# A change to a kernel

A Trainium2 kernel in raw Bass. Each change is traced through the code before it is run; then its result is given, and at the end why.

## The inputs

From the reference program:

~~~python
D_MODEL = 1024
BATCH = 1
SEQ = 512
DEPTH = 2
HEAD_DIM = 64
BLOCK = 128
EPS = 1e-6
NEG = -1e30
A_HEADS = 8
A_KV_HEADS = 2
IDX_HEADS = 8
IDX_DIM = 64
TOPK_MAX = 256
LRU_WIDTH = 512
LRU_BLOCKS = 8
CONV_WIDTH = 4
LRU_C = 8.0
C_HEADS = 8
Q_LORA = 256
KV_LORA = 128
QK_NOPE = 64
QK_ROPE = 32
V_DIM = 64
ROPE_THETA = 10000.0
D_HEADS = 8
D_KV_HEADS = 2
WINDOW = 128
N_BRANCH = 4
BRANCH_WIDTH = 512
N_ALIBI = A_HEADS + D_HEADS
D_FF = 2816
IN_SPLITS = (A_HEADS * HEAD_DIM, A_KV_HEADS * HEAD_DIM, A_KV_HEADS * HEAD_DIM,
             IDX_HEADS * IDX_DIM, IDX_DIM, IDX_HEADS,
             LRU_WIDTH, LRU_WIDTH,
             Q_LORA, KV_LORA + QK_ROPE,
             D_HEADS * HEAD_DIM, D_KV_HEADS * HEAD_DIM, D_KV_HEADS * HEAD_DIM,
             N_BRANCH * D_MODEL)
IN_WIDTH = sum(IN_SPLITS)
kernel_name = "hybrid_gated_dsa_rglru_mla_swa_macaron"
gather_rows = jax.vmap(lambda rows, idx: rows[idx])
~~~

The reference program's inputs, by name, type and shape:

~~~text
x: float32 [1, 512, 1024]
c: float32 [1, 1024]
w_ada: float32 [2, 1024, 9216]
b_ada: float32 [2, 9216]
norm_g: float32 [2, 6, 1024]
ffn1_w_in: float32 [2, 1024, 5632]
ffn1_w_out: float32 [2, 2816, 1024]
w_in: float32 [2, 1024, 7656]
conv_w: float32 [2, 4, 512]
conv_b: float32 [2, 512]
lru_wa: float32 [2, 8, 64, 64]
lru_ba: float32 [2, 512]
lru_wx: float32 [2, 8, 64, 64]
lru_bx: float32 [2, 512]
lru_lambda: float32 [2, 512]
mla_g_q: float32 [2, 256]
mla_g_kv: float32 [2, 128]
mla_w_uq: float32 [2, 256, 768]
mla_w_ukv: float32 [2, 128, 1024]
swa_sinks: float32 [2, 8]
w_branch: float32 [2, 4, 512, 1024]
w_out: float32 [2, 1024, 1024]
ffn2_w_in: float32 [2, 1024, 5632]
ffn2_w_out: float32 [2, 2816, 1024]
~~~

## The kernel

This version passes the check below. Parts that the changes do not touch are left out, as marked.

~~~python
from contextlib import ExitStack
import numpy as np
import concourse.bass as bass
from concourse import mybir
F32 = mybir.dt.float32
F32R = mybir.dt.float32r
ALU = mybir.AluOpType
ACT = mybir.ActivationFunctionType
AX_X = mybir.AxisListType.X
P = 128
DEPTH, D, T, FF = 2, 1024, 512, 2816
KD = D // P
TB = T // P
FT = FF // P
HEADS, HD = 8, 64
# ... lines 16 to 26 left out
RING, LEAD = 4, 3
# ... lines 28 to 36 left out
TR_LAG, PV_LAG = 3, 4
# ... lines 38 to 43 left out
PV_HEADS = 4
PARTS = 4
def mixer_schedule():
# ... lines 47 to 74 left out
    fill = list(quarters([("in", "dk", 0), ("in", "dv", 0)]))
    for n in range(HEADS * (TB - 1)):
        yield ("index", n // HEADS + 1, n % HEADS)
        if n % 3 == 2:
            yield fill.pop(0)
# ... lines 80 to 82 left out
    first = list(quarters([("in", "dq", j) for j in range(4)] + [("in", "aq", j) for j in range(4)] +
# ... lines 84 to 86 left out
    yield from attention([(0, STEPS + 2, [*first[:2], ("vtok", "D"), *first[2:]]),
# ... lines 88 to 90 left out
    fill = list(merge("A"))
    yield ("conv", 0)
    for j in range(LRU_T + 1):
        if j > 0:
            yield ("gelu", j - 1)
        yield fill.pop(0)
        if j < LRU_T:
            yield ("lru", j)
            if j < 3:
                yield ("conv", j + 1)
                yield fill.pop(0)
    yield ("sqrt",)
    for j in range(LRU_T):
        yield ("scan", j)
        yield fill.pop(0)
    yield from fill
# ... lines 107 to 117 left out
MIX_UNITS = [it for it in MIXER if it[0] in UNIT_KINDS]
U_BANK = {it: c for c, it in enumerate(it for it in MIXER if it[0] in ("in", "gate"))}
VTOK_BANK = {"D": 7, "A": U_BANK[("gate", "C", 1)] % 2}
V_BANK, _d = {}, 0
for _it in MIXER:
    if _it[0] == "branch":
        V_BANK[("proj", _it[1], 2 * _it[2])] = _d
        V_BANK[("proj", _it[1], 2 * _it[2] + 1)] = _d + 1
        _d += 2
V_USES = _d
HALF_OF = {it: i for i, it in enumerate(it for it in MIX_UNITS if it[0] == "branch" and it in PARTED)}
FFN_UNITS = 2 * FT + FT
U_FFN = (0, FFN_UNITS + len(MIX_UNITS))
U_MIX = FFN_UNITS
UNITS = 2 * FFN_UNITS + len(MIX_UNITS)
U_OF = {it: U_MIX + i for i, it in enumerate(MIX_UNITS)}
# ... lines 134 to 140 stand in the diff
def ada_chunks(l, f):
    return ADA_FFN[f] - (2 if f == 1 and l == DEPTH - 1 else 0)
def ends(l, n):
    return l == DEPTH - 1 and n == 2
class Signal:
    def __init__(self, sem, per_layer, start=0):
        self.sem, self.per_layer, self.start = sem, per_layer, start
    def at(self, l, n):
        return l * self.per_layer + (self.start + n)
def trunk_kernel(nc, stream, ada, ada0, pars, par0, cvec, ccol, consts, mixc, lruw, x_in, out):
    with ExitStack() as ctx:
        base = 16512
        marks = {}
        def at(name, shape, dt, where):
            return nc.alloc_sbuf_tensor_at(name, shape, dt, offset=base + where)
        K = 1024
        x = at("x", [P, TB, D], F32, 0)
        hH = at("h_high", [P, KD, T], F32R, 16 * K)
        hL = at("h_low", [P, KD, T], F32R, 32 * K)
        xn = at("x_norm", [P, KD, T], F32, 32 * K)
        raw = at("w_raw", [P, RING, 1024], F32, 48 * K)
# ... lines 162 to 178 left out
        c_row = at("c_row", [P, D], F32, M0 + 64 * K)
# ... lines 180 to 252 left out
        ident = tiny("ident", P)
# ... lines 254 to 279 left out
        bank = [ctx.enter_context(nc.psum_tensor(f"bank{i}", [P, T], F32)) for i in range(8)]
        def sig(name, per_layer, start=0):
            return Signal(ctx.enter_context(nc.semaphore(name)), per_layer, start)
        raw_full = [sig(f"raw_full{i}", 0) for i in range(RING)]
        hi_ready = [sig(f"hi_ready{i}", 0) for i in range(RING)]
        lo_ready = [sig(f"lo_ready{i}", 0, 1) for i in range(RING)]
        unit_done = [sig(f"unit_done{i}", 0, 1) for i in range(RING)]
# ... lines 287 to 394 left out
        def lead_of(l, u):
            l, u = (l + 1, u - UNITS) if u >= UNITS else (l, u)
            for name, u0 in (("ffn1", U_FFN[0]), ("mixer", U_MIX), ("ffn2", U_FFN[1])):
                if u0 <= u < u0 + LEAD and (l > 0 or name != "ffn1"):
                    return name, u - u0
            return None
        def weights(l, u):
            at_lead = lead_of(l, u)
            if at_lead:
                return leadH[at_lead[0]][at_lead[1]], leadL[at_lead[0]][at_lead[1]]
            slot = use_of(l, u)[0]
            return wH[:, slot], wL[:, slot]
        def split_high(eng, l, u, i=0):
            slot, n = use_of(l, u)
            eng.wait_ge(raw_full[slot].sem, raw_full[slot].at(0, 16 * (n + i + 1)))
            if lead_of(l, u) is None:
                eng.wait_ge(unit_done[slot].sem, unit_done[slot].at(0, n + i))
            eng.activation(weights(l, u)[0][:, :], raw[:, slot], ACT.Copy).then_inc(hi_ready[slot].sem, 1)
        def split_low(eng, l, u, i=0):
            slot, n = use_of(l, u)
            eng.wait_ge(hi_ready[slot].sem, hi_ready[slot].at(0, n + i + 1))
            high, low = weights(l, u)
            eng.tensor_tensor(low[:, :], raw[:, slot], high[:, :].bitcast(F32), ALU.subtract
                              ).then_inc(lo_ready[slot].sem, 1)
        def unit_ready(eng, l, u, i=0):
            slot, n = use_of(l, u)
            eng.wait_ge(lo_ready[slot].sem, lo_ready[slot].at(0, n + i + 1))
            return slot
        def wait_unit(eng, l, u, i=0):
            slot, n = use_of(l, u)
            eng.wait_ge(unit_done[slot].sem, unit_done[slot].at(0, n + i + 1))
        def product(eng, o, w, col, rows, rhs_h, rhs_l, first, last):
            a, b = w[0][rows, col:col + P], w[1][rows, col:col + P]
            eng.matmul(o, a, rhs_h, start=first, stop=False)
            eng.matmul(o, a, rhs_l, start=False, stop=False)
            return eng.matmul(o, b, rhs_h, start=False, stop=last)
        def token_product(eng, o, w, kt, lhs_h, lhs_l, first, last):
            a, b = w[0][:, kt * T:(kt + 1) * T], w[1][:, kt * T:(kt + 1) * T]
            eng.matmul(o, lhs_h, a, start=first, stop=False)
# ... lines 434 to 437 left out
        def h_at(n):
            return 2 * KD * (n + 1) + (CN if n >= 1 else 0)
        H_C = 2 * KD * 2
        def wait_y(eng, l, n, tb, u_last):
            if tb < TB - 1:
                eng.wait_ge(y_done.sem, y_done.at(l, (TB - 1) * n + tb + 1))
            else:
                wait_unit(eng, l, u_last)
        block = ctx.enter_context(nc.Block())
        @block.sync
        def _(sp):
            sp.dma_start(c_row[:, :], cvec.partition_broadcast(P)).then_inc(consts_in.sem, 16)
            sp.dma_start(parv[:, 0:3 * KD], par0).then_inc(consts_in.sem, 16)
            sp.dma_start(skt[:, 0:KD], ccol).then_inc(consts_in.sem, 16)
            sp.dma_start(ident[:, :], consts[:, 0:P]).then_inc(consts_in.sem, 16)
            for tb in range(TB):
# ... lines 454 to 463 stand in the diff
                slot, n = use_of(l, u)
                if l * UNITS + u >= DEPTH * UNITS:
                    return
                sp.wait_ge(lo_ready[slot].sem, lo_ready[slot].at(0, n + i))
                src = stream[bass.ds(l * UNITS + u + RING * i, 1)]
                sp.dma_start(raw[:, slot], src.rearrange("a p n -> p (a n)")).then_inc(raw_full[slot].sem, 16)
            def load_ada(s, src, l, n):
                sp.wait_ge(ada_used.sem, ada_used.at(l, n + s - 1))
                sp.dma_start(ada_raw[:, s % 2], src.rearrange("a b p n -> p (a b n)")).then_inc(
                    ada_full[s % 2].sem, 16)
            sp.wait_ge(silu_ready.sem, 1)
            sp.dma_start(silu_dram, silu_start[0:1, :]).then_inc(silu_saved.sem, 16)
            sp.wait_ge(silu_saved.sem, 16)
            def save_gain(l, n):
                sp.wait_ge(gain_vec.sem, gain_vec.at(l, n + 1))
                sp.dma_start(gain_dram.rearrange("a (k p) -> p (a k)", p=P), vecC[:, :],
                             allow_slow_non_contiguous=True).then_inc(gain_saved.sem, 16)
            def load_gain(l, n):
                sp.wait_ge(gain_saved.sem, gain_saved.at(l, 16 * (n + 1)))
                sp.dma_start(gain[:, :], gain_dram.partition_broadcast(P)).then_inc(gain_ready.sem, 16)
            def swap_queries(l, u):
                sp.wait_ge(q_raw_ready.sem, q_raw_ready.at(l, u + 1))
                half = ROPE // 2
                for i in range(8):
                    sp.dma_start(q_swap[half * i:half * i + half, :], q_raw[half * (i ^ 1):half * (i ^ 1) + half, :]
                                 ).then_inc(q_swapped.sem, 16)
            def load_silu(l, f):
                sp.wait_ge(ada_free.sem, ada_free.at(l, f + 1))
                sp.dma_start(silu_c[:, :], silu_dram.partition_broadcast(P)).then_inc(silu_in.sem, 16)
# ... lines 493 to 500 left out
            for l in range(DEPTH):
                for f in range(2):
                    opened = LEAD if l == 0 and f == 0 else 0
# ... lines 504 to 508 left out
                    with sp.Fori(1 if opened else 0, ada_chunks(l, f)) as i:
                        load_chunk(l, f, i)
                    with sp.Fori(2 * ada_chunks(l, f), FT // 2) as i:
                        for j in range(4):
                            load_unit(l, U_FFN[f] + j + RING, i)
                    for v in range(FT):
# ... lines 515 to 517 left out
                        if v == LEAD + 1:
                            save_gain(l, 2 * f)
                        if v == LEAD + 3:
                            load_gain(l, 2 * f)
                    if f == 0:
                        wait_unit(sp, l, U_FFN[0] + FFN_UNITS - 1)
                        sp.dma_start(mixcs[:, :], mixc).then_inc(mixc_in.sem, 16)
                        for it in MIX_UNITS:
                            load_unit(l, U_OF[it] + RING)
                            if U_OF[it] == U_OF[("in", "misc", 0)] + LEAD:
                                sp.wait_ge(u_evicted.sem, u_evicted.at(l, U_BANK[("in", "misc", 0)] + 1))
                                sp.dma_start(k_swap[64:80, :], misc[80:96, :]).then_inc(k_swapped.sem, 16)
                                sp.dma_start(k_swap[80:96, :], misc[64:80, :]).then_inc(k_swapped.sem, 16)
                            for u in range(2):
                                if U_OF[it] == U_OF[("uq", u)] + LEAD:
                                    swap_queries(l, u)
                            if U_OF[it] == U_OF[("gate", "B", 0)] + LEAD + 1:
                                save_gain(l, 1)
                            if U_OF[it] == U_OF[("gate", "B", 0)] + LEAD + 3:
                                load_gain(l, 1)
                            if it == ("in", "rg", 0):
                                sp.wait_ge(pv_done.sem, pv_done.at(l, NS // PV_HEADS))
                                sp.dma_start(lru_w[:, :, :], lruw[bass.ds(l, 1)].rearrange("a p t n -> p (a t) n")
                                             ).then_inc(lru_in.sem, 16)
            for i in range(2 * TB):
                tb, half = i // 2, slice(T * (i % 2), T * (i % 2) + T)
                sp.wait_ge(x_ready.sem, x_ready.at(DEPTH - 1, 2 * TB * 2 + i + 1))
                sp.dma_start(out[:, tb, half], x[:, tb, half]).then_inc(stored.sem, 16)
            sp.wait_ge(stored.sem, 16 * 2 * TB)
# ... lines 547 to 561 left out
        for heads in (transposed_at(at_st) for at_st in range(NS + 4)):
            for g in heads[:1]:
                br = keys(g)[0]
                free = [(pt_user.get(where, -1), i) for i, where in enumerate(PT_AT[br])]
# ... lines 566 to 596 left out
        def _(pool):
# ... lines 598 to 600 left out
            def rstd(l, n, tb):
                c = slice(tb, tb + 1)
                pool.wait_ge(msx_ready.sem, msx_ready.at(l, TB * n + tb + 1))
                pool.tensor_tensor(rsx[:, c], msx[:, c], mhalf[:, 0:1], ALU.pow).then_inc(rsx_ready.sem, 1)
            def closing(l, n):
                for tb in range(TB):
                    c = slice(tb, tb + 1)
# ... lines 608 to 619 left out
            for l in range(DEPTH):
                for f in range(2):
                    def turn(i):
                        for pp in range(2):
                            pool.wait_ge(ffn_hi.sem, ffn_hi.at(l, f * FT + 2 * i + pp + 1))
                            m = bass.ds(2 * i + pp, 1)
                            pool.tensor_tensor(fL[:, m, :], act[:, pp:pp + 1, :], fH[:, m, :].bitcast(F32),
                                               ALU.subtract).then_inc(ffn_lo.sem, 1)
                    with pool.Fori(0, FT // 2) as i:
                        turn(i)
# ... lines 630 to 637 left out
        def bank_of(it):
            return bank[{"ckv": 2, "misc": 3}.get(it[1], U_BANK[it] % 2)]
# ... lines 640 to 651 left out
        def scalar_mixer(s, l, split_high, squares_0):
            for it in MIXER:
                kind = it[0]
                opens = it in MIXER[:LEAD + 1]
                if kind in UNIT_KINDS and not opens:
                    split_high(s, l, U_OF[it] + LEAD)
                if kind == "in":
                    name, j = it[1], it[2]
                    if name == "cq":
                        evict(s, l, it, latent[:, j])
                        if j == 1:
                            split_high(s, l, U_OF[it] + LEAD)
                    elif name == "ckv":
                        evict(s, l, it, latent[:, 2])
                    elif name == "misc":
# ... lines 667 to 669 left out
                        split_high(s, l, U_OF[it] + LEAD - 1)
                        split_high(s, l, U_OF[it] + LEAD)
# ... lines 672 to 699 left out
                elif kind == "gate":
# ... lines 701 to 703 left out
                    use = V_BANK.get(("proj", n, m - 2)) if m >= 2 else None
# ... lines 705 to 752 left out
                elif kind == "att":
                    st = it[1]
                    blk = y_block(st)
                    if blk is not None:
                        s.wait_ge(pv_done.sem, pv_done.at(l, HEADS * (blk + 1) // PV_HEADS))
                        cols = slice(blk % TB * P, (blk % TB + 1) * P)
# ... lines 759 to 817 left out
        def _(s):
# ... lines 819 to 859 left out
            def high(l, n, pair, j):
                mine = scaled_on_vector(pair, j)
                so_far = [scaled_on_vector(p, i) for p in range(2) for i in range(KD)][:KD * pair + j + 1].count(mine)
# ... lines 863 to 869 left out
                s.activation(hH[:, j, 2 * P * pair:2 * P * (pair + 1)], src, ACT.Copy).then_inc(hh_ready.sem, 1)
# ... lines 871 to 877 left out
            def opening(l, n, u_first):
# ... lines 879 to 897 left out
                split_high(s, l, u_first + LEAD)
# ... lines 899 to 903 left out
            s.activation(silu_start[:, :], c_row[:, :], ACT.Tanh, scale=0.5).then_inc(c_tanh.sem, 1)
# ... lines 905 to 907 left out
                    s.drain()
                s.activation(junk[:, :, :].rearrange("p a n -> p (a n)"), x[:, tb], ACT.Square,
                             accum_out=sx[:, tb:tb + 1]).then_inc(start_sq.sem, 1)
            s.wait_ge(start_rs.sem, 1)
            for tb in range(2):
                s.activation(x_start[:, tb], x[:, tb], ACT.Copy, scale=rsx[:, tb:tb + 1]).then_inc(start_xn[0].sem, 1)
            split_high(s, 0, 0)
            for j in range(KD):
                s.wait_ge(start_tr.sem, j + 1)
                s.wait_ge(start_vec.sem, j + 1)
                if j >= 2:
                    s.wait_ge(start_h.sem, j - 1)
                s.activation(tu[:, j % 2], bank[4 + j % 4][:, :], ACT.Identity, scale=vecA[:, j:j + 1],
                             bias=mod[:, 7 * KD + j:7 * KD + j + 1]).then_inc(start_hu.sem, 1)
                s.wait_ge(start_hu.sem, j + 1)
                s.activation(hH[:, j], tu[:, j % 2], ACT.Copy).then_inc(start_hh.sem, 1)
# ... lines 924 to 930 stand in the diff
                for f in range(2):
                    u0 = U_FFN[f]
                    def turn(i, first=False):
                        for pp in range(2):
# ... lines 935 to 945 stand in the diff
                    turn(0, True)
                    with s.Fori(1, FT // 2) as i:
                        turn(i)
                    if f == 0:
                        s.wait_ge(sp_in.sem, sp_in.at(l, 1))
                        s.activation(lt[1][:, :], lt[0][:, :], ACT.Exp, scale=-1.0).then_inc(sp_exp.sem, 1)
                    n = 2 * f
                    for q in range(FT - LEAD if ends(l, n) else FT):
                        split_high(s, l, u0 + 2 * FT + q + LEAD)
                        if q == FT // 2:
                            squares_0(l, n, u0 + 2 * FT + FT // 2 - 1)
                    closing(l, n, u0 + FFN_UNITS - 1)
                    if f == 0:
                        opening(l, 0, U_MIX)
                        scalar_mixer(s, l, split_high, squares_0)
                        closing(l, 1, U_OF[("out", KD - 1)])
# ... lines 962 to 994 left out
        def vector_mixer(v, l, diagonal, normalise, gain_build, gains_0):
            kept = None
            for it in MIXER:
                kind = it[0]
                if kind in UNIT_KINDS and kept is not None:
                    split_low(v, l, kept)
                    kept = None
                if it in PARTED:
                    kept = U_OF[it] + LEAD
                elif kind in UNIT_KINDS and it != MIXER[0]:
                    split_low(v, l, U_OF[it] + LEAD)
# ... lines 1006 to 1076 left out
                elif kind == "att":
                    vector_attention(v, l, it[1])
                    if kept is not None:
                        split_low(v, l, kept)
# ... lines 1081 to 1157 left out
        def vector_attention(v, l, st):
# ... lines 1159 to 1161 left out
            for g in ahead:
# ... lines 1163 to 1185 left out
                first = nsink[:, h:h + 1] if br == "D" else 3e38
# ... lines 1187 to 1190 left out
                v.tensor_tensor_reduce(s_sb[:, g % S_SLOTS, 0:w], scores_of(g), bias, 1.0, first, ALU.add,
# ... lines 1192 to 1194 left out
        def y_low(v, l, st):
            blk = y_block(st)
            if blk is not None:
                v.wait_ge(yhi_ready.sem, yhi_ready.at(l, blk + 1))
                cols = slice(blk % TB * P, (blk % TB + 1) * P)
# ... lines 1200 to 1203 left out
        def _(v):
            def diagonal(dst, col):
                return v.tensor_tensor(dst, ident[:, None, :].broadcast_to([P, TB, P]),
# ... lines 1207 to 1249 left out
            def mean_x(l, n, tb):
                c = slice(tb, tb + 1)
# ... lines 1252 to 1256 left out
            def mean_y(l, n, tb):
                c = slice(tb, tb + 1)
# ... lines 1259 to 1263 left out
            def update_x(l, n, tb):
                c = slice(tb, tb + 1)
# ... lines 1266 to 1286 left out
            def low(l, n, pair, j):
                cols = slice(2 * P * pair, 2 * P * (pair + 1))
                v.wait_ge(hh_ready.sem, hh_ready.at(l, h_at(n) + KD * pair + j + 1))
                v.tensor_tensor(hL[:, j, cols], (hu if scaled_on_vector(pair, j) else hu_act)[:, j % 2],
                                hH[:, j, cols].bitcast(F32), ALU.subtract).then_inc(h_ready.sem, 1)
# ... lines 1292 to 1297 left out
            def opening(l, n, u_first):
# ... lines 1299 to 1324 left out
                split_low(v, l, u_first + LEAD)
# ... lines 1326 to 1344 left out
            v.wait_ge(c_tanh.sem, 2)
            v.scalar_tensor_tensor(silu_start[:, :], silu_start[:, :], 1.0, c_row[:, :], ALU.add, ALU.mult)
            v.drain()
            v.tensor_scalar(silu_start[:, :], silu_start[:, :], 0.5, None, ALU.mult).then_inc(silu_ready.sem, 1)
            v.drain()
            v.wait_ge(start_sq.sem, TB)
            v.tensor_scalar(msx, sx[:, 0:TB], 1.0 / D, EPS, ALU.mult, ALU.add).then_inc(start_ms.sem, 1)
            v.wait_ge(start_rs.sem, 1)
            for tb in range(2, TB):
                v.tensor_scalar(x_start[:, tb], x[:, tb], rsx[:, tb:tb + 1], None, ALU.mult
                                ).then_inc(start_xn[1].sem, 1)
            def start_low(j):
                v.wait_ge(start_hh.sem, j + 1)
                v.tensor_tensor(hL[:, j], tu[:, j % 2], hH[:, j].bitcast(F32), ALU.subtract).then_inc(start_h.sem, 1)
            for j in range(KD):
                v.wait_ge(ada_start_in[j].sem, 16)
                v.tensor_tensor_reduce(ada_start[:, 2 * j], ada_start[:, 2 * j], silu_start[:, :], 1.0, parv[:, j:j + 1],
                                       ALU.mult, ALU.add, mod[:, 7 * KD + j:7 * KD + j + 1])
                if j < PE_ROWS:
                    v.drain()
                    v.wait_ge(start_scale.sem, j + 1)
                    v.scalar_tensor_tensor(vecA[:, j:j + 1], bank[3][:, j:j + 1], b1[:, j:j + 1],
# ... lines 1367 to 1372 stand in the diff
                    v.tensor_tensor(vecA[:, j:j + 1], mod[:, 8 * KD + j:8 * KD + j + 1],
                                    parv[:, 2 * KD + j:2 * KD + j + 1], ALU.mult).then_inc(start_vec.sem, 1)
                if j == 0:
                    split_low(v, 0, 0)
# ... lines 1377 to 1386 stand in the diff
            v.sem_inc(xn_ready.sem, TB)
            v.sem_inc(tr_ready.sem, KD)
            v.sem_inc(hu_ready.sem, KD + 1)
            v.sem_inc(hua_ready.sem, KD - 1)
            v.sem_inc(hh_ready.sem, 2 * KD)
            v.sem_inc(h_ready.sem, 2 * KD)
            v.wait_ge(late_in.sem, 32)
            for l in range(DEPTH):
                v.drain()
                pars_load(v, l)
                if l > 0:
                    opening(l, -1, U_FFN[0])
                v.sem_inc(ada_free.sem, 1)
                for f in range(2):
                    u0 = U_FFN[f]
                    c0 = (ADA_OUT + 1) * f
                    def add_bias(c):
                        v.drain()
                        v.tensor_tensor(mod[:, bass.ds(c * KD, KD)], mod_sum[:, :],
                                        parv[:, bass.ds(PAR["b_ada"] + c * KD, KD)], ALU.add)
                        v.drain()
                    def turn(i, half=0, c=None, first=False):
                        def steps(group):
                            if c is not None:
                                for s in ADA_ROWS[half][group]:
                                    if s == 0:
                                        v.wait_ge(silu_in.sem, silu_in.at(l, 16 * (f + 1)))
                                    full = ada_full[s % 2]
                                    v.wait_ge(full.sem, full.at(l, 16 * (4 * c + s // 2 + 1)))
                                    ada_step(s)
                        for pp in range(2):
                            m = f * FT + 2 * i + pp
# ... lines 1419 to 1424 stand in the diff
                                                   ALU.mult)
                            opens = first and pp == 0
                            if not opens:
                                split_low(v, l, u0 + 2 * pp + 1 + LEAD, i)
                                steps(2 * pp + 1)
                            v.drain()
                            wait_unit(v, l, u0 + 2 * pp + 1, i)
# ... lines 1432 to 1438 stand in the diff
                    add_bias(c0)
                    if ada_chunks(l, f) > 1:
                        with v.Fori(1, ada_chunks(l, f)) as i:
                            turn(2 * i, 0, i + c0)
                            turn(2 * i + 1, 1, i + c0)
                            add_bias(i + c0)
                    with v.Fori(2 * ada_chunks(l, f), FT // 2) as i:
                        turn(i)
                    if f == 0:
                        lru_parameters(v, l)
                    n = 2 * f
                    for q in range(FT - LEAD if ends(l, n) else FT):
                        split_low(v, l, u0 + 2 * FT + q + LEAD)
                        if q == 1:
                            gain_build(l, n)
                        if q == FT // 2:
# ... lines 1455 to 1460 left out
                    closing(l, n, u0 + FFN_UNITS - 1)
# ... lines 1462 to 1468 left out
        def out_stage(pe, l, n, u0, units, lhs_h, lhs_l, k_ready, banks_1):
            half = units // 2
            def step(q, kt, tb):
                a, j = q // half, q % half
                k = 2 * j + kt
                cols = slice(tb * P, (tb + 1) * P)
                return token_product(pe, bank[4 - 4 * a + tb][:, :], weights(l, u0 + q), kt, lhs_h[:, k, cols],
                                     lhs_l[:, k, cols], k == 0, k == units - 1)
            for q in range(units - RING):
                if q == half:
                    banks_1()
                slot = unit_ready(pe, l, u0 + q)
                for kt in range(2):
                    if q < half:
                        k_ready(2 * q + kt)
                    for tb in range(TB):
                        mm = step(q, kt, tb)
                mm.then_inc(unit_done[slot].sem, 1)
            if units == 2 * RING:
                banks_1()
            for tb in range(TB):
                if tb == TB - 1 and not ends(l, n):
                    h_block(pe, l, n, 0)
                for q in range(units - RING, units):
                    if tb == TB - 1 and q == units - RING // 2 and not ends(l, n):
                        h_block(pe, l, n, 1)
                    slot = unit_ready(pe, l, u0 + q)
                    for kt in range(2):
                        mm = step(q, kt, tb)
                    if tb == TB - 1:
                        mm.then_inc(unit_done[slot].sem, 1)
                if tb < TB - 1:
                    mm.then_inc(y_done.sem, 1)
        def h_block(pe, l, n, tb):
            pe.wait_ge(xn_ready.sem, xn_ready.at(l, TB * n + tb + 1))
            for j in range(KD):
                at = 2 * P * (j % 2) + P * (tb % 2)
                mm = pe.transpose(bank[4 + j // 2][:, at:at + P], xn[:, j, tb * P:(tb + 1) * P], ident[:, :])
                if tb % 2 and j % 2:
                    mm.then_inc(tr_ready.sem, 1)
        def opening(pe, l, n, units):
            def products(pair, k):
                cols = slice(2 * P * pair, 2 * P * (pair + 1))
                pe.wait_ge(h_ready.sem, h_ready.at(l, h_at(n) + KD * pair + k + 1))
                for j, slot in enumerate(slots):
                    mm = product(pe, bank[j][:, cols], weights(l, units[j]), k * P, slice(0, P), hH[:, k, cols],
                                 hL[:, k, cols], k == 0, k == KD - 1)
                    if pair == 1 and k == KD - 1:
                        mm.then_inc(unit_done[slot].sem, 1)
            slots = [unit_ready(pe, l, u) for u in units]
            pe.wait_ge(x_ready.sem, x_ready.at(l, 2 * (TB * n + 2) + 1))
            for k in range(KD - 2):
                products(0, k)
            pe.wait_ge(hu_ready.sem, hu_ready.at(l, (KD + 1) * (n + 1) + KD // 2 + 1))
            pe.wait_ge(hua_ready.sem, hua_ready.at(l, (KD - 1) * (n + 1) + KD // 2 - 1))
            h_block(pe, l, n, 2)
            h_block(pe, l, n, 3)
            for k in range(KD - 2, KD):
                products(0, k)
            for k in range(KD):
                products(1, k)
        def first_opening(pe):
            def fill(count, b=0):
                for _ in range(count):
                    pe.matmul(bank[b][:, :], ident[:, :], c_row[:, 0:T], start=True, stop=True)
            def scale_row(j):
                pe.wait_ge(ada_start_in[j].sem, 16)
                if j >= 1:
                    pe.wait_ge(start_vec.sem, j)
                for k in range(KD):
                    mm = pe.matmul(bank[3][:, j:j + 1], ada_start[:, 2 * j + 1, k * P:(k + 1) * P], recip[:, k:k + 1],
                                   start=k == 0, stop=k == KD - 1)
                mm.then_inc(start_scale.sem, 1)
            def x_tile(j):
                if j >= 4:
                    pe.wait_ge(start_hu.sem, j - 3)
                for tb in range(TB):
                    mm = pe.transpose(bank[4 + j % 4][:, tb * P:(tb + 1) * P], x_start[:, tb, j * P:(j + 1) * P],
                                      ident[:, :])
                mm.then_inc(start_tr.sem, 1)
            fill(8)
            pe.wait_ge(silu_col_ready.sem, 1)
            scale_row(0)
            pe.wait_ge(start_xn[0].sem, 2)
            pe.wait_ge(start_xn[1].sem, 2)
            for j in range(4):
                x_tile(j)
            fill(3)
            slots = None
            for k in range(KD):
                if k + 1 < PE_ROWS:
                    scale_row(k + 1)
                if 4 <= k + 3 < KD:
                    x_tile(k + 3)
                pe.wait_ge(start_h.sem, k + 1)
                if k == 0:
                    slots = [unit_ready(pe, 0, u) for u in range(LEAD)]
                for j, slot in enumerate(slots):
# ... lines 1567 to 1574 stand in the diff
                if it[0] == "part":
                    part, it = it[2], it[1]
                    steps = range(part * KD // PARTS, (part + 1) * KD // PARTS)
                else:
                    steps = range((PARTS - 1) * KD // PARTS if it in PARTED else 0, KD)
                first, last = steps[0] == 0, steps[-1] == KD - 1
                kind = it[0]
                if kind in ("in", "gate"):
                    slot = use_of(l, U_OF[it])[0]
                    c = U_BANK[it]
                    if first:
                        unit_ready(pe, l, U_OF[it])
                        if it[1] != "misc":
                            pe.wait_ge(u_evicted.sem, u_evicted.at(l, c - 1))
                        ahead = proj_ahead(it)
                        if ahead is not None:
# ... lines 1591 to 1593 left out
                    for k in steps:
                        mm = product(pe, bank_of(it)[:, :], weights(l, U_OF[it]), k * P, slice(0, P), hH[:, k], hL[:, k], k == 0,
                                     k == KD - 1)
                    if last:
                        mm.then_inc(unit_done[slot].sem, 1)
                elif kind == "cstats":
                    for j in range(CN):
                        col = 8 if j == 2 else 0
                        pe.wait_ge(sq_ready.sem, sq_ready.at(l, j + 1))
                        for tb in range(TB):
                            mm = pe.matmul(bank[7][:, col + tb:col + tb + 1], latent_sq[j][:, tb * P:(tb + 1) * P],
                                           ones[:, 0:1], start=j == 0 and tb == 0, stop=True, skip_group_check=True)
                        mm.then_inc(sq_used.sem, 1)
                elif kind == "cbcast":
                    pe.wait_ge(diag2_ready.sem, diag2_ready.at(l, 1))
                    for i in range(2):
                        mm = pe.matmul(bank[5 + i][:, :], ones[:, :], diag2[:, i].rearrange("p t n -> p (t n)"),
                                       start=True, stop=True)
                    mm.then_inc(bc_ready.sem, 1)
                elif kind == "uq":
                    slot = unit_ready(pe, l, U_OF[it])
                    if it[1] == 0:
                        pe.wait_ge(h_ready.sem, h_ready.at(l, H_C + CN))
                    for i in range(3):
                        if it[1] == 1 and i < 2:
                            pe.wait_ge(qn_evicted.sem, qn_evicted.at(l, i + 1))
                        for k in range(2):
                            mm = product(pe, bank[4 + i if i < 2 else 6 + it[1]][:, :], weights(l, U_OF[it]), (2 * i + k) * P, slice(0, P), yH[0][:, k],
                                         yL[0][:, k], k == 0, k == 1)
                        mm.then_inc(uq_done.sem if i < 2 else unit_done[slot].sem, 1)
                elif kind == "ukv":
                    slot = unit_ready(pe, l, U_OF[it])
                    for t in range(8):
# ... lines 1627 to 1633 left out
                        if t < HEADS // 2:
                            mm = product(pe, o[:, :], weights(l, U_OF[it]), P * t, slice(0, P), yH[0][:, 2], yL[0][:, 2],
                                         True, True)
                        else:
                            tb = slice((t - HEADS // 2) * P, (t - HEADS // 2 + 1) * P)
# ... lines 1639 to 1641 left out
                            mm = pe.matmul(o[:, :], yH[0][:, 2, tb], vl, start=False, stop=True)
                        mm.then_inc(kv_done.sem if t < 7 else unit_done[slot].sem, 1)
                elif kind == "wi":
                    pe.wait_ge(u_evicted.sem, u_evicted.at(l, U_BANK[("in", "misc", 0)] + 1))
                    for tb in range(TB):
                        mm = pe.transpose(bank[3][:, tb * P:(tb + 1) * P], misc[:, tb * P:(tb + 1) * P], ident[:, :])
                    mm.then_inc(wi_psum.sem, 1)
                elif kind == "index":
# ... lines 1650 to 1659 left out
                    for i in range(2 if n % 2 == 0 else 0):
                        rows = slice(64 * i, 64 * i + 64)
                        pe.matmul(bank[4 + (n + i) % 4][:, 0:P * (b + 1)], iq[rows, h // 2, b * P:(b + 1) * P],
                                  (misc, ik)[i][rows, 0:P * (b + 1)], start=True, stop=True).then_inc(dots_ready.sem, 1)
                elif kind == "vtok":
# ... lines 1665 to 1668 left out
                    for tb in range(TB):
                        mm = pe.transpose(bank[VTOK_BANK[br]][:, tb * P:(tb + 1) * P], src[:, tb * P:(tb + 1) * P], ident[:, :])
                    mm.then_inc(vt_psum.sem, 1)
# ... lines 1672 to 1675 left out
                elif kind == "branch":
                    n, mp = it[1], it[2]
                    slot = use_of(l, U_OF[it])[0]
                    if first:
                        unit_ready(pe, l, U_OF[it])
                    i = Y_OF[n]
                    if mp == 0 and first:
# ... lines 1683 to 1686 left out
                    for step in steps:
# ... lines 1688 to 1694 left out
                        mm = product(pe, proj_bank(n, 2 * mp + m)[:, :], weights(l, U_OF[it]), step * P, slice(0, P), yH[i][:, k], yL[i][:, k],
                                     k == 0, k == 3)
                        if step == 3 and it in HALF_OF:
                            mm.then_inc(proj_half.sem, 1)
                    if last:
                        mm.then_inc(unit_done[slot].sem, 1)
# ... lines 1701 to 1721 left out
        def tensor_attention(pe, l, st):
            if st < NS:
# ... lines 1724 to 1733 left out
                q = slice(b * P, (b + 1) * P)
                kk = slice(k0 * P, (k0 + nk) * P)
                if br == "C" and g % 4 == 0:
                    if g > 0:
                        pe.wait_ge(shifted.sem, shifted.at(l, g))
                    for i in range(4):
                        rows = slice(64 * (i % 2), 64 * (i % 2) + 64)
                        pe.matmul(scores_of(g + i), qN[rows, (h + i) // 2, q], kN[rows, (h + i) // 2, kk],
                                  start=True, stop=False)
                    for i in range(4):
                        rows = slice(32 * i, 32 * i + 32)
                        pe.matmul(scores_of(g + i), qR[rows, h // 4, q], kR[rows, kk], start=False,
                                  stop=True).then_inc(scores_ready.sem, 1)
                elif br != "C" and g % 4 == 0:
                    pe.wait_ge(shifted.sem, shifted.at(l, scores_freed(g)))
                    qq, kx = (aq, ak) if br == "A" else (dq, dk)
                    for i in range(4):
                        rows = slice(64 * (i % 2), 64 * (i % 2) + 64)
# ... lines 1752 to 1755 left out
            for e, g in enumerate(heads):
# ... lines 1757 to 1760 left out
                for i in range(nk):
                    mm = pe.transpose(bank[6][:, (e * nk + i) * P:(e * nk + i + 1) * P],
                                      s_sb[:, g % S_SLOTS, i * P:(i + 1) * P], ident[:, :])
                mm.then_inc(pt_ready.sem, 1)
        def tensor_values(pe, l, st):
            first = st - PV_LAG - (PV_HEADS - 1)
            pe.wait_ge(pt_evicted.sem, pt_evicted.at(l, first + PV_HEADS))
            if first % HEADS == 0 and first > 0:
                pe.wait_ge(ylo_ready.sem, ylo_ready.at(l, first // HEADS))
            if first % STEPS == 0:
                pe.wait_ge(vt_ready.sem, vt_ready.at(l, max(1, first // STEPS)))
            for g in range(first, first + PV_HEADS, 2):
                pair = g % HEADS // 2
                for i in range(keys(g)[4]):
                    for e in range(2):
# ... lines 1776 to 1779 left out
                        mm = pe.matmul(bank[7][HD * e:HD * e + HD, pair * P:(pair + 1) * P], vv,
                                       pt_sb[br][PT_PLACE[g + e]][:, at0:at0 + P], start=i == 0,
                                       stop=i == nk - 1)
            mm.then_inc(pv_done.sem, 1)
        @block.tensor
        def _(pe):
            for slot in range(RING):
                pe.sem_inc(unit_done[slot].sem, 1)
            pe.wait_ge(consts_in.sem, 16 * 4)
            first_opening(pe)
            pe.wait_ge(late_in.sem, 32)
            for l in range(DEPTH):
                for f in range(2):
                    u0 = U_FFN[f]
                    def turn(i, units=range(4)):
                        for j in units:
                            if j % 2 == 0:
                                pe.wait_ge(pair_done.sem, pair_done.at(l, f * FT + 2 * i + j // 2 - 1))
                            slot = unit_ready(pe, l, u0 + j, i)
                            for k in range(KD):
                                mm = product(pe, bank[j][:, :], weights(l, u0 + j + RING), k * P, slice(0, P), hH[:, k], hL[:, k],
                                             k == 0, k == KD - 1)
                            mm.then_inc(unit_done[slot].sem, 1)
# ... lines 1803 to 1809 stand in the diff
                        pe.wait_ge(ffn_lo.sem, ffn_lo.at(l, f * FT + k + 1))
                    def banks_1():
                        pe.wait_ge(pair_done.sem, pair_done.at(l, f * FT + FT))
                    out_stage(pe, l, 2 * f, u0 + 2 * FT, FT, fH, fL, k_ready, banks_1)
                    if f == 0:
                        tensor_mixer(pe, l)
def _units(w_ffn_in, w_ffn_out):
    gu = w_ffn_in.reshape(KD, P, 2, FT, P).transpose(3, 2, 1, 0, 4).reshape(2 * FT, P, KD * P)
    wo = w_ffn_out.reshape(FT // 2, 2, P, 2, D // 2).transpose(3, 0, 2, 1, 4).reshape(FT, P, KD * P)
    return [gu, wo]
def _tile(w, cols):
    return w[:, cols].reshape(-1, P, len(cols)).transpose(1, 0, 2).reshape(1, P, -1)
def _mixer_units(w_in, w_uq, w_ukv, w_branch, w_out):
    splits = {}
    at = 0
    for name, n in (("a_q", 512), ("a_k", 128), ("a_v", 128), ("i_q", 512), ("i_k", 64), ("i_w", 8), ("r_x", 512),
# ... lines 1826 to 1883 left out
def kernel(**inputs):
# ... lines 1885 to 1892 left out
    stream = np.concatenate(parts, axis=0)
# ... lines 1894 to 1897 left out
    scale0 = np.concatenate([scale0[:, :PE_ROWS], w_ada[0, 1, PE_ROWS:].transpose(1, 0, 2)], axis=1)
# ... lines 1899 to 1912 left out
    for i, name in enumerate(("lru_wa", "lru_wx")):
        for n in range(8):
            rows = slice(64 * (n % 2), 64 * (n % 2) + 64)
            lruw[:, rows, LRU_T * i + n // 2, rows] = a[name][:, n]
    consts, mixc = _constants()
    arrays = {
        "stream": stream, "ada": ada, "ada0": ada0, "pars": pars, "par0": par0, "cvec": a["c"],
# ... lines 1920 to 1931 left out
~~~

## The check

Each version is built for the chip and then run in the instruction-level simulator with its race detector on. The run must end, and the outputs must be finite and agree with the reference within bounds. A version can fail by a data race, a semaphore race, a deadlock, NaN or inf, wrong values, a read of memory that it has not written, or a refusal by the build. The simulator fills memory that was never written with NaN and refuses most reads of bytes that still belong to an earlier tile. The race detector takes semaphore waits and drains, with what follows from them, as order. Queue order serves between TensorE's matmuls and transposes, except in the row-tile case below; on another engine it does not order a compute instruction's write after an earlier compute instruction's read, whatever the distance. It also counts as data races, when nothing orders them, two engines on one PSUM bank and 32-partition quadrant, reads included; two matmuls from different row tiles of one tiling mode into one bank and quadrant; and two Pool instructions in which different Q7 cores both read or both write the same 16 partitions, the cores being counted from each operand's start partition. A wait on an engine's compute instruction covers its earlier compute instructions. Most reads of SBUF or PSUM bytes last written under another tensor's name are refused, padding included.

## Change 1, to the kernel above

~~~diff
--- before.py
+++ after.py
@@ -134,7 +134,8 @@
 ADA_FFN = (5, 3)
 ADA_OUT = ADA_FFN[0]
 ADA_GROUPS = KD
-PE_ROWS = 2
+PE_ROWS = 3
+FOURTH_AT = {2: [0], 3: [1], 5: [2], 6: [3]}
 ADA_ROWS = [[[], [0], [1], [2]], [[3], [4], [5, 6], [7]]]
 ADA_LOADS = [[[], [0, 1], [2], [3]], [[4], [5], [6], [7]]]
 C_IN = 32
@@ -454,10 +455,8 @@
                 sp.dma_start(x[:, tb], x_in[:, tb]).then_inc(x_loaded[tb].sem, 16)
             for g in range(KD):
                 sp.dma_start(ada_start[:, 2 * g:2 * g + 2], ada0[:, 2 * g:2 * g + 2]).then_inc(ada_start_in[g].sem, 16)
-                if g == 0:
-                    for u in range(LEAD):
-                        sp.dma_start(raw[:, u], stream[u]).then_inc(raw_full[u].sem, 16)
-            sp.dma_start(raw[:, LEAD], stream[LEAD]).then_inc(raw_full[LEAD].sem, 16)
+                for u in {0: range(LEAD), 2: [LEAD]}.get(g, ()):
+                    sp.dma_start(raw[:, u], stream[u]).then_inc(raw_full[u].sem, 16)
             sp.dma_start(ones[:, :], consts[:, P:2 * P]).then_inc(late_in.sem, 16)
             sp.dma_start(all_par[:, :, :], pars).then_inc(late_in.sem, 16)
             def load_unit(l, u, i=0):
@@ -924,7 +923,8 @@
                 if j == 0:
                     for u in range(1, LEAD):
                         split_high(s, 0, u)
-            split_high(s, 0, LEAD)
+                elif j == 2:
+                    split_high(s, 0, LEAD)
             for l in range(DEPTH):
                 if l > 0:
                     opening(l, -1, U_FFN[0])
@@ -935,11 +935,15 @@
                             m = f * FT + 2 * i + pp
                             if not first or pp:
                                 split_high(s, l, u0 + 2 * pp + LEAD, i)
+                            joined = first and pp == 0 and l == 0 and f == 0
+                            if joined:
+                                split_high(s, l, u0 + 2 * pp + 1 + LEAD, i)
                             wait_unit(s, l, u0 + 2 * pp, i)
                             s.wait_ge(pair_done.sem, pair_done.at(l, m - 1))
                             s.activation(tanh_g[:, pp], bank[2 * pp][:, :], ACT.Tanh, scale=0.5
                                          ).then_inc(gate_tanh.sem, 1)
-                            split_high(s, l, u0 + 2 * pp + 1 + LEAD, i)
+                            if not joined:
+                                split_high(s, l, u0 + 2 * pp + 1 + LEAD, i)
                             s.wait_ge(pair_done.sem, pair_done.at(l, m + 1))
                             s.activation(fH[:, bass.ds(2 * i + pp, 1), :], act[:, pp:pp + 1, :], ACT.Copy
                                          ).then_inc(ffn_hi.sem, 1)
@@ -1367,6 +1371,8 @@
                                            parv[:, 2 * KD + j:2 * KD + j + 1], ALU.add, ALU.mult
                                            ).then_inc(start_vec.sem, 1)
                 else:
+                    if j == 2:
+                        start_low(j - 1)
                     v.tensor_tensor_reduce(ada_start[:, 2 * j + 1], ada_start[:, 2 * j + 1], silu_start[:, :], 1.0,
                                            b1[:, j:j + 1], ALU.mult, ALU.add, mod[:, 8 * KD + j:8 * KD + j + 1])
                     v.drain()
@@ -1377,10 +1383,11 @@
                     start_low(0)
                     for u in range(1, LEAD):
                         split_low(v, 0, u)
-                elif j >= 2:
+                elif j >= 3:
                     start_low(j - 1)
+                if j == LEAD:
+                    split_low(v, 0, LEAD)
             start_low(KD - 1)
-            split_low(v, 0, LEAD)
             v.sem_inc(sx_ready.sem, 2 * TB)
             v.sem_inc(msx_ready.sem, TB)
             v.sem_inc(rsx_ready.sem, TB)
@@ -1419,6 +1426,9 @@
                             if not first or pp:
                                 split_low(v, l, u0 + 2 * pp + LEAD, i)
                             steps(2 * pp)
+                            joined = first and pp == 0 and l == 0 and f == 0
+                            if joined:
+                                split_low(v, l, u0 + 2 * pp + 1 + LEAD, i)
                             v.wait_ge(ffn_lo.sem, ffn_lo.at(l, m - 1))
                             v.wait_ge(gate_tanh.sem, gate_tanh.at(l, m + 1))
                             v.scalar_tensor_tensor(act[:, pp], tanh_g[:, pp], 1.0, bank[2 * pp][:, :], ALU.add,
@@ -1432,7 +1442,8 @@
                             v.tensor_tensor(act[:, pp], act[:, pp], bank[2 * pp + 1][:, :], ALU.mult
                                             ).then_inc(pair_done.sem, 1)
                             if opens:
-                                split_low(v, l, u0 + 2 * pp + 1 + LEAD, i)
+                                if not joined:
+                                    split_low(v, l, u0 + 2 * pp + 1 + LEAD, i)
                                 steps(2 * pp + 1)
                     turn(0, 0, c0, True)
                     turn(1, 1, c0)
@@ -1567,8 +1578,17 @@
                     mm = product(pe, bank[j][:, :], weights(0, j), k * P, slice(0, P), hH[:, k], hL[:, k], k == 0, k == KD - 1)
                     if k == KD - 1:
                         mm.then_inc(unit_done[slot].sem, 1)
-                if PE_ROWS - 1 <= k < KD - 2:
+                if k == 1:
                     fill(1, 3)
+                for k4 in FOURTH_AT.get(k, ()):
+                    if k4 == 0:
+                        unit_ready(pe, 0, LEAD)
+                    product(pe, bank[LEAD][:, :], weights(0, LEAD), k4 * P, slice(0, P), hH[:, k4], hL[:, k4], k4 == 0,
+                            False)
+            for k4 in range(KD // 2, KD):
+                mm = product(pe, bank[LEAD][:, :], weights(0, LEAD), k4 * P, slice(0, P), hH[:, k4], hL[:, k4], False,
+                             k4 == KD - 1)
+            mm.then_inc(unit_done[LEAD].sem, 1)
         def tensor_mixer(pe, l):
             opening(pe, l, 0, [U_OF[it] for it in MIXER[:LEAD]])
             for it in MIXER[LEAD:]:
@@ -1803,7 +1823,7 @@
                     pe.wait_ge(pair_done.sem, pair_done.at(l, f * FT))
                     if f or l:
                         opening(pe, l, 1 if f else -1, [u0 + j for j in range(LEAD)])
-                    turn(0, range(LEAD, 4))
+                    turn(0, range(LEAD if f or l else LEAD + 1, 4))
                     with pe.Fori(1, FT // 2) as i:
                         turn(i)
                     def k_ready(k):
~~~

### Trace

1. The hunks, in order.
 - Constants: `PE_ROWS` goes from 2 to 3. `FOURTH_AT` places k4 = 0..3 of a fourth unit at k = 2, 3, 5, 6.
 - sync: `raw[:, LEAD]` is loaded after `ada_start` group 2 instead of after all groups.
 - scalar start: `split_high(s, 0, LEAD)` moves to j == 2.
 - scalar FFN turn: the split of unit 4 comes before the first tanh when `joined`.
 - vector start, first hunk: inside `else`, `if j == 2: start_low(j - 1)`.
 - vector start, second hunk: `elif j >= 2` becomes `elif j >= 3`; `split_low(v, 0, LEAD)` moves to j == 3.
 - vector FFN turn: two hunks move the low split of unit 4 under `joined`.
 - tensor: the fill is at k == 1 only. The fourth unit's products go to `bank[3]`, and `unit_done[3]` is incremented after the loop.
 - tensor FFN: the first turn of layer 0 has `range(4, 4)`, so no units.

2. sync loads. The ring slots are 0..3 and `LEAD` is 3. `raw[:, 3]` is loaded once, with +16 on `raw_full[3]`. Before the change it was also loaded once. The count is unchanged and the load has no wait that it could lose. This closes.

3. Scalar start. At j == 2 `split_high(s, 0, 3)` waits for `raw_full[3]`, which the sync queue raises from a load with no condition on the compute engines. Unit 3 is not a lead for layer 0 ffn1, so `unit_done[3] >= unit_done.at(0, n)` applies. With start=1 and n=0 that is 1, which `pe.sem_inc(unit_done[slot].sem, 1)` supplies before `first_opening`. No cycle arises here.

4. `scale_row` with three rows. PE runs `scale_row(0)` first, `scale_row(1)` at k=0 and `scale_row(2)` at k=1. Each writes column j of `bank[3]` and raises `start_scale`. Row 2 waits for `start_vec >= 2`. Vector j=0, 1, 2 take the branch `if j < PE_ROWS`, wait for `start_scale >= j + 1`, and read `bank[3][:, j:j+1]`. The host code concatenates `scale0[:, :PE_ROWS]` with transposed rows from `PE_ROWS` on, so the layout follows the constant. This closes.

5. Count of `start_low` calls. Suspicion: does every j in 0..7 still get its call? Vector trips, with `PE_ROWS` = 3:
 - j=0: first branch, then `if j == 0` calls `start_low(0)` and splits units 1 and 2.
 - j=1: first branch. `elif j >= 3` is false. No call.
 - j=2: 2 < 3, so the first branch again. The new line `if j == 2: start_low(j - 1)` stands in the `else`, which is not entered. `elif j >= 3` is false. No call.
 - j=3: `else`, but j is not 2. Then `start_low(2)`, then `split_low(v, 0, 3)`.
 - j=4..7: `start_low(3)` to `start_low(6)`.
 - after the loop: `start_low(7)`.
 The calls are 0, 2, 3, 4, 5, 6, 7. `start_low(1)` is never issued. The old `elif j >= 2` issued it at j=2.

6. Consequence for data. `start_low(1)` is the instruction in the start that writes `hL[:, 1]`. In the printed lines the other writer of `hL` is `low(l, n, pair, j)`, which belongs to the later openings. So `hL[:, 1]` has no writer before `first_opening` ends.

7. Does PE reach its read? At k=1 PE waits for `start_h >= 2`. Increments so far: `start_low(0)` gives 1. The second comes from `start_low(2)`, which waits for `start_hh >= 3`. Scalar j=2 gives that: it needs `start_tr >= 3` (x_tile 0..3 are done early), `start_vec >= 3` (vector j=2, fed by `scale_row(2)`, which PE issues ahead of its k=1 wait), and `start_h >= 1`. All are met. So `start_h` becomes 2 and PE passes with the count made by the wrong block.

8. The read. At k=1, `product(..., hH[:, 1], hL[:, 1], ...)` issues `eng.matmul(o, a, rhs_l, ...)` with `rhs_l = hL[:, 1]`, 512 fp32 per partition that no start instruction wrote under the name `h_low`. These bytes lie at 32K + 2K, shared with `x_norm`. They are either never written (NaN) or hold bytes under another name. What else lies there is in left-out lines, but both cases are failures.

9. Would a race come before it? `fill(1, 3)` at k=1 writes `bank[3]` after vector's read of column 2. PE's wait for `start_h >= 2` rests on `start_low(2)`, which follows that read on the vector engine, so it is ordered. The overwrite of `tu[:, 1]` by scalar j=3 waits for `start_h >= 2`, from an instruction that waited on `start_hh >= 3`. That covers scalar's own read of `tu[:, 1]` at j=1. No race appears there.

10. Later effect. `start_h` ends at 7. At k=7 PE waits for `start_h >= 8`, and nothing else printed increments it. Scalar j=7 needs only 6, which `start_low(6)` supplies, so scalar and vector finish the start and PE stops for good at k=7. A hang is thus also certain if the run gets beyond k=1.

11. The fourth unit. At k=2 the first product in `bank[3]` has start=True, and later ones accumulate through k4 = 7. The Trainium skill's PSUM page says a `first_mm` clears the whole bank's bits in the written quadrants, so the scale columns and the filler leave nothing behind. Scale reads ended at vector j=2, before `start_h` 2. `unit_ready(pe, 0, 3)` waits on `split_low(v, 0, 3)` at vector j=3, which is not behind PE's k=2. The `joined` splits of unit 4 need `unit_done[0]`, which PE raises in the k=7 products. PE never gets there, so they stall only as part of step 10.

12. Weighing. The missing `start_low(1)` gives two certain faults on every schedule: the read of `hL[:, 1]` at k=1, and the hang of PE at k=7. The read comes first in execution, so a refusal there is the expected first message. If the simulator lets the NaN pass, the hang or a NaN report follows.

Verdict before the run: it reads memory that it has not written, or goes out of bounds (chance of passing: 3 in 100).

### Result

The version read memory that it had not written, or went out of bounds.

~~~text
RuntimeError: Attempt to read data for sbuf tensor h_low_51 (id: 8) accessed memory that's uninitialized
~~~

## Trying a fix

Steps 5, 6 and 8 found it: `h_low_51` is `hL`, whose block 1 lacks `start_low(1)`. The repair must issue it at j = 2, after the read of `bank[3]` column 2, so that `start_h >= 2` still orders `fill(1, 3)` behind that read.

~~~diff
--- before.py
+++ after.py
@@ -1372,6 +1372,4 @@
                                            ).then_inc(start_vec.sem, 1)
                 else:
-                    if j == 2:
-                        start_low(j - 1)
                     v.tensor_tensor_reduce(ada_start[:, 2 * j + 1], ada_start[:, 2 * j + 1], silu_start[:, :], 1.0,
                                            b1[:, j:j + 1], ALU.mult, ALU.add, mod[:, 8 * KD + j:8 * KD + j + 1])
@@ -1384,5 +1382,5 @@
                     for u in range(1, LEAD):
                         split_low(v, 0, u)
-                elif j >= 3:
+                elif j >= 2:
                     start_low(j - 1)
                 if j == LEAD:
~~~

The calls become `start_low(0)` to `start_low(7)`, in order, so `start_h` reaches 8 and each wait again counts its own block. At j = 2 the call needs `start_hh >= 2`, which scalar supplies without column 2, so no cycle arises. The remaining risk is the earlier split of unit 3: `wH[:, 3]` may share bytes with a start buffer in left-out lines. Counts and orders that are printed close, so a pass is likelier. Chance of passing: 77 in 100.

The patched version passed the check.

The pass confirms that block 1 of `hL` is written before its read and that the start ends; it was not run on a chip. The patch cures the fault. It gives up the early place that the change meant for `start_low(1)`. A call under `j == 2` at the end of the branch `if j < PE_ROWS` would serve equally, and so would one at j = 3 ahead of `start_low(2)`: what the order needs is a place after that read, not the trip j = 2 itself. Ahead of the `bank[3]` read, nothing would hold `fill(1, 3)` back. The forecast's risk about `wH[:, 3]` rested on left-out lines, and the check found no fault there.

## Why change 1 failed

A count shows how many calls ran, not which block each wrote: by the code, a matmul needs its own block's write ordered before it. Before the change, `elif j >= 2` stood outside the `PE_ROWS` branch and issued block 1's call at j = 2 for either value of the constant.

A chip would be harmed too, by the code: the matmul would use whatever those bytes hold, and at k = 7 the tensor engine would wait for a count of 8 with 7 increments printed (not run).

The trace in hindsight. The forecast of the trace was right. Step 5 decided it by listing the calls per trip, and step 8 followed that to the read which fits the message; both hold. Step 8 left open what lies in the bytes; the message settles that they were uninitialized. Step 9 holds too and bears on the repair, since it names the vector read that must precede `fill(1, 3)`. The hang of step 10 was not run; the patched version has the eighth call and so lacks it.

To carry over. When a change alters a constant that selects a branch, or moves a call guarded by a loop index into such a branch, list the calls for every index: a counting semaphore does not show which block was skipped.
